# Rotary-embedding scores kernel: in-place rotation in the input tiles, whole-batch loads, and one shared token layout for q and k

A Trainium2 kernel in Tile, reviewed for correctness before it was run.

## The reference

~~~python
import numpy as np
def setup_inputs():
    batch, seq, heads, dim = 16, 512, 16, 64
    return {
        "q": np.random.randn(batch, seq, heads, dim).astype(np.float32),
        "k": np.random.randn(batch, seq, heads, dim).astype(np.float32),
        "cos": np.random.randn(seq, dim // 2).astype(np.float32),
        "sin": np.random.randn(seq, dim // 2).astype(np.float32),
    }
def reference(q: np.ndarray, k: np.ndarray, cos: np.ndarray, sin: np.ndarray) -> np.ndarray:
    batch, seq, heads, dim = q.shape
    half_dim = dim // 2
    q1, q2 = q[..., :half_dim], q[..., half_dim:]
    cos_q = cos[None, :, None, :]
    sin_q = sin[None, :, None, :]
    q_rot = np.concatenate([
        q1 * cos_q - q2 * sin_q,
        q1 * sin_q + q2 * cos_q
    ], axis=-1)
    k1, k2 = k[..., :half_dim], k[..., half_dim:]
    k_rot = np.concatenate([
        k1 * cos_q - k2 * sin_q,
        k1 * sin_q + k2 * cos_q
    ], axis=-1)
    scores = np.einsum('bshd,bthd->bsht', q_rot, k_rot)
    return scores.astype(np.float32)
import numpy as _np_drawn
_drawn = setup_inputs
def setup_inputs():
    _np_drawn.random.seed(100232850)
    return _drawn()
~~~

## The kernel before

This version passed the check below.

~~~python
from contextlib import ExitStack
import concourse.bass as bass
import concourse.tile as tile
from concourse import bass_utils, mybir
from concourse.masks import make_identity
from concourse._compat import with_exitstack
@with_exitstack
def kernel_body(
    ctx: ExitStack,
    tc: tile.TileContext,
    q: bass.AP,
    k: bass.AP,
    cos: bass.AP,
    sin: bass.AP,
    out: bass.AP,
):
    nc = tc.nc
    fp32 = mybir.dt.float32
    mult = mybir.AluOpType.mult
    add = mybir.AluOpType.add
    B, S, H, D = q.shape
    HD = D // 2
    P = 128
    C = S // P
    HP = H // 2
    NST = B * C
    G = H // C
    const_pool = ctx.enter_context(tc.tile_pool(name="const", bufs=1))
    in_pool = ctx.enter_context(tc.tile_pool(name="in", bufs=2))
    rot_pool = ctx.enter_context(tc.tile_pool(name="rot", bufs=2))
    kt_pool = ctx.enter_context(tc.tile_pool(name="kt", bufs=2))
    qt_pool = ctx.enter_context(tc.tile_pool(name="qt", bufs=2))
    stage_pool = ctx.enter_context(tc.tile_pool(name="stage", bufs=3))
    ps_s_pool = ctx.enter_context(tc.psum_pool(name="ps_s", bufs=3))
    ps_t_pool = ctx.enter_context(tc.psum_pool(name="ps_t", bufs=2))
    q_v = q.rearrange("b (p c) h d -> b p c h d", c=C)
    k_v = k.rearrange("b (c p) h d -> b p c h d", c=C)
    o_v = out.rearrange("b (p c) h t -> b c p h t", c=C)
    ident = const_pool.tile([P, P], fp32, name="ident")
    tabs = {}
    def load_tables(which, pat):
        for name, src in (("cos", cos), ("sin", sin)):
            t = const_pool.tile([P, C, HD], fp32, name=f"{name}_{which}")
            nc.scalar.dma_start(t, src.rearrange(pat, c=C))
            tabs[name, which] = t
    def build_table(which):
        ss = const_pool.tile([P, C, 2, HD], fp32, name=f"ss_{which}")
        nc.scalar.copy(out=ss[:, :, 0, :], in_=tabs["sin", which])
        nc.scalar.mul(ss[:, :, 1, :], tabs["sin", which], -1.0)
        tabs["ss", which] = ss.rearrange("p c x j -> p c (x j)")
    in_tiles = {}
    IN_BUFS = {"k": 3, "q": 2}
    def in_tile(which, pair):
        t = in_pool.tile(
            [P, 2, H * D], fp32, tag=which + "_in", bufs=IN_BUFS[which], name=which + "_sb"
        )
        in_tiles[which, pair] = t
        return t
    st_first = [stage_pool.tile([P, H, S], fp32, tag="stage", name="st") for _ in range(2)]
    early = stage_pool.tile([P, 2 * C * H * D], fp32, tag="stage", name="early")
    units = {}
    def load_units(which, head, heads):
        n = C * heads * D
        t = early[:, load_units.used : load_units.used + n]
        load_units.used += n
        t = t.rearrange("p (c e) -> p c e", c=C)
        src = (k_v if which == "k" else q_v)[0, :, :, head : head + heads, :]
        nc.sync.dma_start(t.rearrange("p c (h d) -> p c h d", d=D), src)
        for h in range(0, heads, G):
            units[which, (head + h) // G] = t[:, :, D * h : D * (h + G)]
    load_units.used = 0
    def load_pair(which, pair):
        b, x = divmod(pair, C // 2)
        if b >= B:
            return
        t = in_tile(which, pair)
        src = (k_v if which == "k" else q_v)[b, :, 2 * x : 2 * x + 2]
        nc.sync.dma_start(t.rearrange("p c (h d) -> p c h d", h=H), src)
    rots = {}
    def rope(which, n):
        a = rot_pool.tile([P, H * D], fp32, tag="rot_" + which, name=which + "_rot")
        bt = rot_pool.tile([P, H * D], fp32, tag="part", name="part")
        cs, ss = tabs["cos", which], tabs["ss", which]
        if n < C:
            src = units[which, n]
            sv = "p c (g j) -> p c g j"
            v1 = "p (c g j) -> p c g j"
            k1 = {"c": C, "j": HD}
            cs = cs.unsqueeze(2).to_broadcast((P, C, 2 * G, HD))
            ss = ss.unsqueeze(2).to_broadcast((P, C, G, D))
            k2 = {"c": C, "j": D}
        else:
            src = in_tiles[which, n // 2][:, n % 2]
            sv = "p (g j) -> p g j"
            v1 = "p (g j) -> p g j"
            k1 = {"j": HD}
            cs = cs[:, n % C].unsqueeze(1).to_broadcast((P, 2 * H, HD))
            ss = ss[:, n % C].unsqueeze(1).to_broadcast((P, H, D))
            k2 = {"j": D}
        swapped = bass.AP(bt.tensor, bt.offset + HD, [bt.ap[0], (D, H), (-HD, 2), (1, HD)])
        a4 = a.rearrange("p (h x j) -> p h x j", x=2, j=HD)
        rots[which, n] = a
        return [
            lambda: nc.vector.tensor_tensor(
                a.rearrange(v1, **k1), src.rearrange(sv, j=HD), cs, op=mult
            ),
            lambda: nc.vector.tensor_tensor(
                bt.rearrange(v1, **k2), src.rearrange(sv, j=D), ss, op=mult
            ),
            lambda: nc.vector.tensor_tensor(a4, a4, swapped, op=add),
        ]
    kT = {}
    qT = {}
    def transposed(which, n, g):
        rot = rots[which, n]
        bank = ps_t_pool.tile([P, 4, P], fp32, tag="ps_t", name="bank")
        for x in range(4):
            if n < C:
                src = rot.rearrange("p (c e) -> p c e", c=C)[:, x, P * g : P * (g + 1)]
            else:
                src = rot[:, P * (4 * g + x) : P * (4 * g + x + 1)]
            nc.tensor.transpose(bank[:, x, :], src, ident)
        if which == "q":
            if n not in qT:
                qT[n] = qt_pool.tile([P, HP, P], fp32, tag="qT", name="qT_t")
            dst = qT[n][:, 4 * g : 4 * g + 4, :]
        else:
            b = n // C
            if b not in kT:
                kT[b] = kt_pool.tile([P, HP, S], fp32, tag="kT", name="kT_t")
            t = kT[b].rearrange("p h (c t) -> p h c t", c=C)
            dst = t[:, 2 * n + g] if n < C else t[:, 4 * g : 4 * g + 4, n % C]
        return bank, dst
    def scores(i, p, st):
        ps = ps_s_pool.tile([P, 2, S], fp32, tag="ps_s", name="ps")
        b = i // C
        if b == 0:
            c, hp = divmod(p, 2)
            lhs, rhs = qT[i][:, C * hp + c], kT[0][:, 2 * i + hp]
        else:
            lhs, rhs = qT[i][:, p], kT[b][:, p]
        for r in range(2):
            nc.tensor.matmul(
                out=ps[:, r, :],
                lhsT=lhs[64 * r : 64 * r + 64, :],
                rhs=rhs[64 * r : 64 * r + 64, :],
                start=True,
                stop=True,
            )
        nc.scalar.copy(out=st[:, 2 * p : 2 * p + 2, :], in_=ps)
        if b == 0 and p % 2 == 1:
            c = p // 2
            nc.sync.dma_start(o_v[0, c, :, G * i : G * (i + 1)], st[:, G * c : G * (c + 1)])
        elif b > 0 and p == HP - 1:
            nc.sync.dma_start(o_v[b, i % C], st)
    def tr_act(which, n):
        for g in range(2):
            bank, dst = transposed(which, n, g)
            nc.scalar.copy(out=dst, in_=bank)
    def run(ops):
        for op in ops:
            op()
    with tc.manual_schedule():
        load_tables("k", "(c p) j -> p c j")
        load_tables("q", "(p c) j -> p c j")
        for head, heads in ((0, G), (G, H - G)):
            load_units("k", head, heads)
            load_units("q", head, heads)
        load_pair("k", 2)
        load_pair("q", 2)
        load_pair("k", 3)
        make_identity(nc, ident)
        build_table("k")
        build_table("q")
        run(rope("k", 0))
        tr_act("k", 0)
        run(rope("q", 0))
        tr_act("q", 0)
        for i in range(C):
            st = st_first[i] if i < 2 else stage_pool.tile([P, H, S], fp32, tag="stage", name="st")
            late = []
            if i > 0:
                late = [("k", C + i - 1, 0), ("k", C + i - 1, 1)]
            if i < C - 1:
                dve = rope("k", i + 1) + rope("q", i + 1) + rope("k", C + i)
                nxt = [("k", i + 1), ("q", i + 1)]
            else:
                dve = rope("q", C) + rope("k", C + i) + rope("q", C + 1) + rope("k", 2 * C)
                nxt = [("q", C), ("k", C + i)]
            for p in range(HP):
                scores(i, p, st)
                if p in (0, 1) and late:
                    bank, dst = transposed(*late.pop(0))
                    dve.pop(0)()
                    nc.vector.tensor_copy(out=dst, in_=bank)
                if i == 0 and p == 1:
                    load_pair("k", 4)
                if i == 0 and p == 3:
                    load_pair("q", 3)
                if p in (2, 6):
                    m = len(dve) - (6 if p == 2 else 3) + (-3 if i == C - 1 else 0)
                    run(dve[:m])
                    dve = dve[m:]
                    tr_act(*nxt.pop(0))
            run(dve)
            if i == 1:
                load_pair("k", 5)
            elif i == 3:
                load_pair("q", 4)
                load_pair("k", 6)
        for i in range(C, NST):
            tr = {}
            if i + 1 < NST:
                tr[1], tr[3] = ("q", i + 1, 0), ("q", i + 1, 1)
            if i + C < NST:
                tr[5], tr[6] = ("k", i + C, 0), ("k", i + C, 1)
            dve = []
            if i + 2 < NST:
                dve += rope("q", i + 2)
            if i + 1 + C < NST:
                dve += rope("k", i + 1 + C)
            st = stage_pool.tile([P, H, S], fp32, tag="stage", name="st")
            for p in range(HP):
                scores(i, p, st)
                if p not in tr:
                    continue
                bank, dst = transposed(*tr[p])
                if tr[p][0] == "q":
                    run(dve[:1])
                    dve = dve[1:]
                    nc.vector.tensor_copy(out=dst, in_=bank)
                else:
                    nc.scalar.copy(out=dst, in_=bank)
            run(dve)
            if i % 2 == 1:
                load_pair("q", (i + 1) // 2 + 2)
            else:
                load_pair("k", (i + 4) // 2 + 3)
_INS = ['q', 'k', 'cos', 'sin']
_OUTS = [((16, 512, 16, 512), 'float32')]
def kernel(**inputs):
    import numpy as _np
    import concourse.bacc as _bacc
    import concourse.tile as _tile
    from concourse import mybir as _mybir
    from concourse.bass_utils import run_bass_kernel_spmd as _run
    nc = _bacc.Bacc("TRN2", target_bir_lowering=False, num_devices=1)
    arrays, args = {}, []
    for name in _INS:
        a = _np.ascontiguousarray(inputs[name])
        if a.dtype.kind in "iu":
            a = a.astype(_np.int64)
        arrays[f"in_{name}_dram"] = a
        args.append(nc.dram_tensor(f"in_{name}_dram", a.shape, _mybir.dt.from_np(a.dtype), kind="ExternalInput").ap())
    for i, (shape, dtype) in enumerate(_OUTS):
        dt = _mybir.dt.from_np(_np.dtype(dtype))
        args.append(nc.dram_tensor(f"out_{i}_dram", shape, dt, kind="ExternalOutput").ap())
    with _tile.TileContext(nc) as tc:
        kernel_body(tc, *args)
    r = _run(nc, [arrays], core_ids=[0])
    got = tuple(r.results[0][f"out_{i}_dram"] for i in range(len(_OUTS)))
    return got[0]
~~~

## The change

The change removes the separate rotated tiles. Each rotation now multiplies and adds inside the loaded q or k tile, using a single scratch tile `part`, and the PE transposes read the rotated input directly. The freed SBUF lets q and k be loaded one whole batch per DMA, with 16 KiB contiguous per partition. q and k now share the `(p c)` token layout, so one set of cos/sin tables serves both, and the natural order of t is restored in the PSUM evacuation copies.

~~~diff
--- before.py
+++ after.py
@@ -26,112 +26,96 @@
     NST = B * C
     G = H // C
     const_pool = ctx.enter_context(tc.tile_pool(name="const", bufs=1))
     in_pool = ctx.enter_context(tc.tile_pool(name="in", bufs=2))
-    rot_pool = ctx.enter_context(tc.tile_pool(name="rot", bufs=2))
+    part_pool = ctx.enter_context(tc.tile_pool(name="part", bufs=1))
     kt_pool = ctx.enter_context(tc.tile_pool(name="kt", bufs=2))
     qt_pool = ctx.enter_context(tc.tile_pool(name="qt", bufs=2))
     stage_pool = ctx.enter_context(tc.tile_pool(name="stage", bufs=3))
     ps_s_pool = ctx.enter_context(tc.psum_pool(name="ps_s", bufs=3))
     ps_t_pool = ctx.enter_context(tc.psum_pool(name="ps_t", bufs=2))
-    q_v = q.rearrange("b (p c) h d -> b p c h d", c=C)
-    k_v = k.rearrange("b (c p) h d -> b p c h d", c=C)
+    dram = {
+        "q": q.rearrange("b (p c) h d -> b p c h d", c=C),
+        "k": k.rearrange("b (p c) h d -> b p c h d", c=C),
+    }
     o_v = out.rearrange("b (p c) h t -> b c p h t", c=C)
     ident = const_pool.tile([P, P], fp32, name="ident")
-    tabs = {}
-    def load_tables(which, pat):
-        for name, src in (("cos", cos), ("sin", sin)):
-            t = const_pool.tile([P, C, HD], fp32, name=f"{name}_{which}")
-            nc.scalar.dma_start(t, src.rearrange(pat, c=C))
-            tabs[name, which] = t
-    def build_table(which):
-        ss = const_pool.tile([P, C, 2, HD], fp32, name=f"ss_{which}")
-        nc.scalar.copy(out=ss[:, :, 0, :], in_=tabs["sin", which])
-        nc.scalar.mul(ss[:, :, 1, :], tabs["sin", which], -1.0)
-        tabs["ss", which] = ss.rearrange("p c x j -> p c (x j)")
-    in_tiles = {}
-    IN_BUFS = {"k": 3, "q": 2}
-    def in_tile(which, pair):
-        t = in_pool.tile(
-            [P, 2, H * D], fp32, tag=which + "_in", bufs=IN_BUFS[which], name=which + "_sb"
-        )
-        in_tiles[which, pair] = t
-        return t
+    cos_t = const_pool.tile([P, C, HD], fp32, name="cos_t")
+    sin_t = const_pool.tile([P, C, HD], fp32, name="sin_t")
+    ss_t = const_pool.tile([P, C, 2, HD], fp32, name="ss_t")
+    ss_v = ss_t.rearrange("p c x j -> p c (x j)")
     st_first = [stage_pool.tile([P, H, S], fp32, tag="stage", name="st") for _ in range(2)]
     early = stage_pool.tile([P, 2 * C * H * D], fp32, tag="stage", name="early")
     units = {}
+    used = [0]
     def load_units(which, head, heads):
         n = C * heads * D
-        t = early[:, load_units.used : load_units.used + n]
-        load_units.used += n
-        t = t.rearrange("p (c e) -> p c e", c=C)
-        src = (k_v if which == "k" else q_v)[0, :, :, head : head + heads, :]
+        t = early[:, used[0] : used[0] + n].rearrange("p (c e) -> p c e", c=C)
+        used[0] += n
+        src = dram[which][0, :, :, head : head + heads, :]
         nc.sync.dma_start(t.rearrange("p c (h d) -> p c h d", d=D), src)
         for h in range(0, heads, G):
             units[which, (head + h) // G] = t[:, :, D * h : D * (h + G)]
-    load_units.used = 0
-    def load_pair(which, pair):
-        b, x = divmod(pair, C // 2)
+    batches = {}
+    def load(which, b):
         if b >= B:
             return
-        t = in_tile(which, pair)
-        src = (k_v if which == "k" else q_v)[b, :, 2 * x : 2 * x + 2]
-        nc.sync.dma_start(t.rearrange("p c (h d) -> p c h d", h=H), src)
-    rots = {}
+        t = in_pool.tile([P, C, H * D], fp32, tag=which + "_in", name=which + "_sb")
+        batches[which, b] = t
+        nc.sync.dma_start(t.rearrange("p c (h d) -> p c h d", h=H), dram[which][b])
     def rope(which, n):
-        a = rot_pool.tile([P, H * D], fp32, tag="rot_" + which, name=which + "_rot")
-        bt = rot_pool.tile([P, H * D], fp32, tag="part", name="part")
-        cs, ss = tabs["cos", which], tabs["ss", which]
+        part = part_pool.tile([P, H * D], fp32, tag="part", name="part")
         if n < C:
-            src = units[which, n]
-            sv = "p c (g j) -> p c g j"
-            v1 = "p (c g j) -> p c g j"
-            k1 = {"c": C, "j": HD}
-            cs = cs.unsqueeze(2).to_broadcast((P, C, 2 * G, HD))
-            ss = ss.unsqueeze(2).to_broadcast((P, C, G, D))
-            k2 = {"c": C, "j": D}
+            x = units[which, n]
+            sv, k1, k2 = "p c (g j) -> p c g j", {"j": HD}, {"j": D}
+            cs = cos_t.unsqueeze(2).to_broadcast((P, C, 2 * G, HD))
+            ss = ss_v.unsqueeze(2).to_broadcast((P, C, G, D))
+            pv = part.rearrange("p (c g j) -> p c g j", c=C, j=D)
+            x5 = x.rearrange("p c (h x j) -> p c h x j", x=2, j=HD)
+            p5 = part.rearrange("p (c h x j) -> p c h x j", c=C, x=2, j=HD)
+            adds = [(x5[:, :, :, y], p5[:, :, :, 1 - y]) for y in range(2)]
         else:
-            src = in_tiles[which, n // 2][:, n % 2]
-            sv = "p (g j) -> p g j"
-            v1 = "p (g j) -> p g j"
-            k1 = {"j": HD}
-            cs = cs[:, n % C].unsqueeze(1).to_broadcast((P, 2 * H, HD))
-            ss = ss[:, n % C].unsqueeze(1).to_broadcast((P, H, D))
-            k2 = {"j": D}
-        swapped = bass.AP(bt.tensor, bt.offset + HD, [bt.ap[0], (D, H), (-HD, 2), (1, HD)])
-        a4 = a.rearrange("p (h x j) -> p h x j", x=2, j=HD)
-        rots[which, n] = a
-        return [
-            lambda: nc.vector.tensor_tensor(
-                a.rearrange(v1, **k1), src.rearrange(sv, j=HD), cs, op=mult
-            ),
-            lambda: nc.vector.tensor_tensor(
-                bt.rearrange(v1, **k2), src.rearrange(sv, j=D), ss, op=mult
-            ),
-            lambda: nc.vector.tensor_tensor(a4, a4, swapped, op=add),
-        ]
+            x = batches[which, n // C][:, n % C]
+            sv, k1, k2 = "p (g j) -> p g j", {"j": HD}, {"j": D}
+            cs = cos_t[:, n % C].unsqueeze(1).to_broadcast((P, 2 * H, HD))
+            ss = ss_v[:, n % C].unsqueeze(1).to_broadcast((P, H, D))
+            pv = part.rearrange(sv, **k2)
+            x4 = x.rearrange("p (h x j) -> p h x j", x=2, j=HD)
+            swapped = bass.AP(part.tensor, part.offset + HD, [part.ap[0], (D, H), (-HD, 2), (1, HD)])
+            adds = [(x4, swapped)]
+        xs, xc = x.rearrange(sv, **k2), x.rearrange(sv, **k1)
+        def products():
+            nc.vector.tensor_tensor(pv, xs, ss, op=mult)
+            nc.vector.tensor_tensor(xc, xc, cs, op=mult)
+        def sums():
+            for y, z in adds:
+                nc.vector.tensor_tensor(y, y, z, op=add)
+        return [products, sums]
     kT = {}
     qT = {}
-    def transposed(which, n, g):
-        rot = rots[which, n]
+    def transposed(which, n, g, copy):
         bank = ps_t_pool.tile([P, 4, P], fp32, tag="ps_t", name="bank")
         for x in range(4):
             if n < C:
-                src = rot.rearrange("p (c e) -> p c e", c=C)[:, x, P * g : P * (g + 1)]
+                src = units[which, n][:, x, P * g : P * (g + 1)]
             else:
-                src = rot[:, P * (4 * g + x) : P * (4 * g + x + 1)]
+                src = batches[which, n // C][:, n % C, P * (4 * g + x) : P * (4 * g + x + 1)]
             nc.tensor.transpose(bank[:, x, :], src, ident)
+        src = bank
         if which == "q":
             if n not in qT:
                 qT[n] = qt_pool.tile([P, HP, P], fp32, tag="qT", name="qT_t")
             dst = qT[n][:, 4 * g : 4 * g + 4, :]
         else:
             b = n // C
             if b not in kT:
                 kT[b] = kt_pool.tile([P, HP, S], fp32, tag="kT", name="kT_t")
-            t = kT[b].rearrange("p h (c t) -> p h c t", c=C)
-            dst = t[:, 2 * n + g] if n < C else t[:, 4 * g : 4 * g + 4, n % C]
-        return bank, dst
+            if n < C:
+                dst = kT[b][:, 2 * n + g].rearrange("p (t c) -> p t c", c=C)
+                src = bank.rearrange("p c t -> p t c")
+            else:
+                dst = kT[b][:, 4 * g : 4 * g + 4, P * (n % C) : P * (n % C + 1)]
+        copy(out=dst, in_=src)
     def scores(i, p, st):
         ps = ps_s_pool.tile([P, 2, S], fp32, tag="ps_s", name="ps")
         b = i // C
         if b == 0:
@@ -139,76 +123,65 @@
             lhs, rhs = qT[i][:, C * hp + c], kT[0][:, 2 * i + hp]
         else:
             lhs, rhs = qT[i][:, p], kT[b][:, p]
         for r in range(2):
+            po, rh = ps[:, r, :], rhs[64 * r : 64 * r + 64, :]
             nc.tensor.matmul(
-                out=ps[:, r, :],
-                lhsT=lhs[64 * r : 64 * r + 64, :],
-                rhs=rhs[64 * r : 64 * r + 64, :],
-                start=True,
-                stop=True,
+                out=po, lhsT=lhs[64 * r : 64 * r + 64, :], rhs=rh, start=True, stop=True
             )
-        nc.scalar.copy(out=st[:, 2 * p : 2 * p + 2, :], in_=ps)
+        so, si = st[:, 2 * p : 2 * p + 2, :], ps
+        if b > 0:
+            so = so.rearrange("s r (t c) -> s r t c", c=C)
+            si = si.rearrange("s r (c t) -> s r t c", c=C)
+        nc.scalar.copy(out=so, in_=si)
         if b == 0 and p % 2 == 1:
             c = p // 2
             nc.sync.dma_start(o_v[0, c, :, G * i : G * (i + 1)], st[:, G * c : G * (c + 1)])
         elif b > 0 and p == HP - 1:
             nc.sync.dma_start(o_v[b, i % C], st)
     def tr_act(which, n):
         for g in range(2):
-            bank, dst = transposed(which, n, g)
-            nc.scalar.copy(out=dst, in_=bank)
+            transposed(which, n, g, nc.scalar.copy)
     def run(ops):
         for op in ops:
             op()
     with tc.manual_schedule():
-        load_tables("k", "(c p) j -> p c j")
-        load_tables("q", "(p c) j -> p c j")
+        for t, src in ((cos_t, cos), (sin_t, sin)):
+            nc.scalar.dma_start(t, src.rearrange("(p c) j -> p c j", c=C))
         for head, heads in ((0, G), (G, H - G)):
             load_units("k", head, heads)
             load_units("q", head, heads)
-        load_pair("k", 2)
-        load_pair("q", 2)
-        load_pair("k", 3)
+        load("k", 1)
+        load("q", 1)
         make_identity(nc, ident)
-        build_table("k")
-        build_table("q")
-        run(rope("k", 0))
-        tr_act("k", 0)
-        run(rope("q", 0))
-        tr_act("q", 0)
+        nc.scalar.copy(out=ss_t[:, :, 0, :], in_=sin_t)
+        nc.scalar.mul(ss_t[:, :, 1, :], sin_t, -1.0)
+        for which in ("k", "q"):
+            run(rope(which, 0))
+            tr_act(which, 0)
         for i in range(C):
             st = st_first[i] if i < 2 else stage_pool.tile([P, H, S], fp32, tag="stage", name="st")
-            late = []
-            if i > 0:
-                late = [("k", C + i - 1, 0), ("k", C + i - 1, 1)]
             if i < C - 1:
                 dve = rope("k", i + 1) + rope("q", i + 1) + rope("k", C + i)
                 nxt = [("k", i + 1), ("q", i + 1)]
             else:
                 dve = rope("q", C) + rope("k", C + i) + rope("q", C + 1) + rope("k", 2 * C)
                 nxt = [("q", C), ("k", C + i)]
             for p in range(HP):
                 scores(i, p, st)
-                if p in (0, 1) and late:
-                    bank, dst = transposed(*late.pop(0))
-                    dve.pop(0)()
-                    nc.vector.tensor_copy(out=dst, in_=bank)
-                if i == 0 and p == 1:
-                    load_pair("k", 4)
-                if i == 0 and p == 3:
-                    load_pair("q", 3)
+                if p in (0, 1) and i > 0:
+                    run(dve[:1])
+                    dve = dve[1:]
+                    transposed("k", C + i - 1, p, nc.vector.tensor_copy)
+                if p == 3 and i < 2:
+                    load("kq"[i], 2)
                 if p in (2, 6):
-                    m = len(dve) - (6 if p == 2 else 3) + (-3 if i == C - 1 else 0)
+                    m = len(dve) - (4 if p == 2 else 2) - (2 if i == C - 1 else 0)
                     run(dve[:m])
                     dve = dve[m:]
                     tr_act(*nxt.pop(0))
             run(dve)
-            if i == 1:
-                load_pair("k", 5)
-            elif i == 3:
-                load_pair("q", 4)
-                load_pair("k", 6)
+        load("k", 3)
         for i in range(C, NST):
             tr = {}
             if i + 1 < NST:
                 tr[1], tr[3] = ("q", i + 1, 0), ("q", i + 1, 1)
@@ -223,20 +196,19 @@
             for p in range(HP):
                 scores(i, p, st)
                 if p not in tr:
                     continue
-                bank, dst = transposed(*tr[p])
                 if tr[p][0] == "q":
                     run(dve[:1])
                     dve = dve[1:]
-                    nc.vector.tensor_copy(out=dst, in_=bank)
+                    transposed(*tr[p], nc.vector.tensor_copy)
                 else:
-                    nc.scalar.copy(out=dst, in_=bank)
+                    transposed(*tr[p], nc.scalar.copy)
             run(dve)
-            if i % 2 == 1:
-                load_pair("q", (i + 1) // 2 + 2)
-            else:
-                load_pair("k", (i + 4) // 2 + 3)
+            if i % C == C - 2:
+                load("q", i // C + 2)
+            elif i % C == C - 1:
+                load("k", i // C + 3)
 _INS = ['q', 'k', 'cos', 'sin']
 _OUTS = [((16, 512, 16, 512), 'float32')]
 def kernel(**inputs):
     import numpy as _np
~~~

## The check

The check is the build for the chip, then a run in the instruction-level simulator with its race detector on. The run must end, and the outputs must be finite and agree with the reference within bounds. The ways it can end:

A. it passes
B. a data race: two accesses to the same memory (SBUF, PSUM or DRAM) that nothing orders, a PSUM bank conflict among them
C. a semaphore race: a wait that different increments can meet, or an increment or clear that is not ordered with a wait and can change what the wait sees
D. deadlock or hang: instructions wait on each other for ever, whether the build finds the cycle, the simulator stops, or the run times out
E. NaN or inf turns up in an output or on the way
F. wrong values: finite, but they differ from the reference by more than the check allows
G. a read of memory that was never written or still holds another tile's data, or an access out of bounds
H. the build refuses the kernel: no space, an operand or instruction that the hardware rules do not allow, or a check of the builder such as low-precision accumulation
I. the chip stops the program with an error

## The review, before the run

**SBUF space.** Per partition:
- stage: 3 × 32 KiB = 96 KiB
- `k_in` and `q_in`: 2 × 2 × 16 KiB = 64 KiB
- kT: 32 KiB; qT: 8 KiB; part: 4 KiB
- constants: 2.5 KiB

The total is 206.5 KiB, against 204.5 KiB before. The Trainium skill's SBUF page gives about 208 KiB usable, so about 1.5 KiB remains. A second `part` buffer would not have fitted; `bufs=1` does. PSUM is unchanged at 3 × 2 + 2 × 1 = 8 banks.

**Token order of k.** Partition p, chunk c now holds t = 4p + c.
- Batch 0: `dst = kT[b][:, 2 * n + g].rearrange("p (t c) -> p t c", c=C)` with `bank.rearrange("p c t -> p t c")` stores chunk c, row t at column 4t + c. kT[0] is in natural order, and the plain score copy is right.
- Later batches: kT columns are c·128 + p. The score copy reads `"s r (c t) -> s r t c"` and writes `"s r (t c) -> s r t c"`, so column c·128 + t goes to 4t + c. The `b > 0` guard matches.
- cos and sin use the same `(p c)` pattern, so angles agree with tokens.

**Rotation arithmetic.** `ss_t` is [sin, −sin]. `products` fills all 1024 elements of `part` from unmodified x, and only then scales x by cos. The sums give x1·cos − x2·sin and x2·cos + x1·sin. For n < C the add is split in two, which keeps three free dimensions. The score copy also has three free dimensions, [2, 128, 4], the same count as the existing vector operands.

**In-place ordering.** A second rotation or an early transpose would corrupt data, so the lists were counted at two closures per rope.
- i = 0: six closures; p = 2 runs 2 (k1), p = 6 runs 2 (q1), the tail runs k4.
- i = 1, 2: p = 0 and 1 run k(i+1), p = 2 gives m = 0, p = 6 runs q(i+1), the tail runs k(C+i).
- i = 3: eight closures; q4 at p = 0 and 1, m = 6 − 4 − 2 = 0 at p = 2, then m = 6 − 2 − 2 = 2 runs k7; the tail runs q5 and k8.
- Steady loop: q(i+1) and k(i+C) were rotated in trip i−1.

Each unit is rotated once, before its transpose.

**`part` with one slot.** Several tiles are created ahead, but slots are taken at first write. The lists run products, sums, products, sums, so no second `part` is written before the previous one is read.

**Input slots (two per tag).**
- k1 and k2 are held at first. k3 is loaded after the first loop, and k1's last reader, the k7 transpose, is at i = 3, p = 6.
- q3 is loaded after i = 6, and q7's transposes are at p = 1 and 3 of that trip.
- k4 is loaded after i = 7, and k11's transposes are at p = 5 and 6.
- First uses: q8 at i = 6, k12 at i = 7, q12 at i = 10, k16 at i = 11, all after their loads. The final calls stop at `b >= B`.

**Stage, kT, qT.** `early` is now read until the q3 transposes at i = 2, p = 6. The tiles for i = 2 and 3 can take the slots of `st_first`, and i = 4 comes after `early` is finished. kT[2] is first written at i = 4, after kT[0]'s last read at i = 3. Each qT tile is first written after its predecessor-but-one was last read. Every wait points to earlier program order, so no cycle appears.

**Other checks.** `load_units` consumes 1024 + 1024 + 3072 + 3072 = 8192 elements, exactly `early`. Matmul start/stop flags and output DMAs are unchanged. The hand-built `swapped` AP keeps its earlier form and stays inside `part`.

The place that deserves least trust is the SBUF margin, followed by the permuted PSUM reads on ScalarE. Both hold on the numbers.

Chances: A 89%, B 2%, C 1%, D 2%, E 0.5%, F 2%, G 1%, H 2%, I 0.5%.

Forecast: A.

## The result

The version passed the check. It also gave the right result on a Trainium2 chip.

## Why

**In-place rotation.** Because x is both source and destination, order inside a rotation matters. `products` runs `nc.vector.tensor_tensor(pv, xs, ss, op=mult)` first, so `part` is built from unrotated x. Only then does `nc.vector.tensor_tensor(xc, xc, cs, op=mult)` scale x. With those two lines swapped, `part` would hold x·cos·sin, which is finite and wrong (not run). The adds read `part` and the element they overwrite, never the other half of x, so splitting them for batch 0 loses nothing.

**Rotation before transpose.** A rope is now two closures instead of three, and the slice constants of the first loop were rescaled, while the steps that run one closure at a time still run one: `m = len(dve) - (4 if p == 2 else 2) - (2 if i == C - 1 else 0)`.
- At i = 0 the list has six entries: two run at p = 2, two at p = 6, two in the tail.
- At i = 1 and 2 the p = 0 and 1 steps use two, p = 2 gives m = 0, p = 6 gives m = 2, and the tail runs two.
- At i = 3 the list has eight: two go at p = 0 and 1, m = 0 at p = 2, m = 2 at p = 6, and four remain for the tail.

In each case the unit that `tr_act` takes has just had both closures run. With the old constants, i = 0, p = 2 would give m = 0, and k1 would be transposed unrotated (not run). The input tile already holds loaded data, so that slip would read valid bytes and show only as wrong values.

**One scratch slot.** `part` has `bufs=1`, and several `part` tiles are created before any is written. The closures always run as products, sums, products, sums, in creation order. Each `part` is therefore fully read before the next first write asks for the slot. Running two `products` before the first `sums` would make the second wait for a release that comes later in code.

**Input slots.** Each of `k_in` and `q_in` has two slots of a whole batch. `load("k", 3)` stands after the first loop, and the last readers of k batch 1 are the k7 transposes at i = 3, p = 6. `load("q", 3)` follows trip i = 6, whose p = 1 and p = 3 steps transpose q7. `load("k", 4)` follows trip i = 7, whose p = 5 and p = 6 steps transpose k11. Each of these three loads asks for a slot whose readers stand earlier in code, and its first use comes at least one trip later.

**Token order.** Partition p, chunk c holds token 4p + c for both q and k, so one pair of tables serves both. For batch 0 the kT copy undoes the permutation (`bank.rearrange("p c t -> p t c")`). For later batches the score copy does so (`si.rearrange("s r (c t) -> s r t c", c=C)`). The `if b > 0:` guard keeps these exclusive; without it batch 0 would be permuted twice (not run).

**Space.** The tiles come to 206.5 KiB per partition. The run shows that this builds. One more 4 KiB `part` buffer would make 210.5 KiB, above the roughly 208 KiB that the SBUF page of the Trainium skill gives as usable (not run).

**Not settled.** No run left any single line out, so that each of these orderings matters is known from counting, not from an experiment. Speed is not shown either.

## On a chip

The Trainium skill's VectorE page reports that back-to-back vector instructions without a semaphore can read stale data on the chip, and here, where both closures run together, `sums` reads x directly after the cos product writes it, so correctness rests on the waits that Tile inserts. The race detector reported no unordered access, and the correct result on the chip agrees with the waits being present. It does not show how the kernel behaves under every timing.

## The review in hindsight

The forecast was right. The deciding step was counting the lists "at two closures per rope" for i = 0, for i = 1 and 2, and for i = 3, together with the check that `products` reads x before scaling it. The slot table for `k_in` and `q_in` closed the deadlock question for those two tags by placing each load after the last transposes of the batch it replaces.

One changed place was passed over. `transposed` now evacuates its own bank, so in both loops the rotation closure is issued before the transposes instead of between them and the copy. The review never mentions that move. It is harmless: the closure works on a different unit from the one being transposed, and it stands earlier in code, so nothing earlier waits on something later. The review also did not remark that an early transpose from an in-place tile would read loaded, valid data, which makes the closure count the only guard apart from the comparison with the reference.

## What to carry to other kernels

When a separate result tile is folded into its input, check that every read of the old value is ordered before the overwrite, and count that each unit is transformed exactly once before its consumer; a premature read that is itself ordered touches valid data and may show up as nothing but wrong values. When the number of steps per unit changes, recompute every slice constant for each kind of trip, the first and last included. When loads grow to cover more work per slot, place each load after the last reader of the tile it replaces, and sum the SBUF bytes again.
